# A change to a kernel

A Trainium2 kernel in raw Bass. Each change is traced through the code before it is run; then its result is given, and at the end why.

## The inputs

From the reference program:

~~~python
D_MODEL = 1024
BATCH = 1
SEQ = 256
DEPTH = 2
DEC_BATCH = 8
DEC_SEQ = 1
PAST_LEN = 1024
PAGE_SIZE = 128
HEAD_DIM = 128
ROPE_THETA = 500000.0
EPS = 1e-6
QBLK = 128
NEG = -1e30
N_EVEN = (DEPTH + 1) // 2
N_ODD = DEPTH // 2
A_HEADS = 4
A_QK_DIM = HEAD_DIM // 2
A_WIDTH = A_HEADS * HEAD_DIM
B_HEADS = 4
B_WIDTH = B_HEADS * HEAD_DIM
IDX_HEADS = 4
IDX_DIM = 64
IDX_TOPK = 256
C_HEADS = 4
C_WIDTH = C_HEADS * HEAD_DIM
CMP_BLK = 32
CMP_STRIDE = 16
CMP_HIDDEN = 256
SEL_BLK = 64
N_SEL = 16
C_WINDOW = 512
FORCE_BONUS = 1e4
D_PAIRS = ((128, 1), (512, 4), (2048, 16))
D_HEADS = 4
D_WIDTH = D_HEADS * HEAD_DIM
EVEN_SPLITS = (A_WIDTH, A_WIDTH, A_WIDTH, A_WIDTH, B_WIDTH, HEAD_DIM, HEAD_DIM, B_WIDTH, IDX_HEADS * IDX_DIM, IDX_DIM, IDX_HEADS)
E_EVEN = sum(EVEN_SPLITS)
ODD_SPLITS = (C_WIDTH, HEAD_DIM, HEAD_DIM, HEAD_DIM, HEAD_DIM, HEAD_DIM, HEAD_DIM, 3 * C_HEADS, C_WIDTH) + (D_WIDTH,) * (3 * len(D_PAIRS)) + (D_WIDTH,)
E_ODD = sum(ODD_SPLITS)
~~~

The reference program's inputs, by name, type and shape:

~~~text
x_prompt: float32 [1, 256, 1024]
x_sample: float32 [8, 1, 1024]
cache_a_k: float32 [1, 80, 128, 4, 2, 64]
cache_a_v: float32 [1, 80, 128, 4, 128]
cache_b_k: float32 [1, 80, 128, 128]
cache_b_v: float32 [1, 80, 128, 128]
cache_b_idx: float32 [1, 80, 128, 64]
cache_c_cmp_k: float32 [1, 80, 128, 128]
cache_c_cmp_v: float32 [1, 80, 128, 128]
cache_c_sel_k: float32 [1, 80, 128, 128]
cache_c_sel_v: float32 [1, 80, 128, 128]
state_c_win_k: float32 [1, 8, 512, 128]
state_c_win_v: float32 [1, 8, 512, 128]
state_d_k0: float32 [1, 8, 128, 4, 128]
state_d_v0: float32 [1, 8, 128, 4, 128]
state_d_k1: float32 [1, 8, 512, 4, 128]
state_d_v1: float32 [1, 8, 512, 4, 128]
state_d_k2: float32 [1, 8, 1024, 4, 128]
state_d_v2: float32 [1, 8, 1024, 4, 128]
page_table: int32 [8, 8]
pre_norm: float32 [2, 1024]
post_norm: float32 [2, 1024]
w_in_even: float32 [1, 1024, 3652]
w_out_even: float32 [1, 1024, 1024]
diff_lambda: float32 [1, 4, 64]
w_in_odd: float32 [1, 1024, 6924]
w_out_odd: float32 [1, 1024, 1024]
cmp_pos: float32 [1, 2, 32, 128]
cmp_w1: float32 [1, 2, 32, 128, 256]
cmp_w2: float32 [1, 2, 256, 128]
~~~

## The kernel

This version passes the check below. Parts that the changes do not touch are left out, as marked.

~~~python
import math
from contextlib import ExitStack
import numpy as np
import concourse.bass as bass
from concourse import mybir
F32 = mybir.dt.float32
I32 = mybir.dt.int32
U16 = mybir.dt.uint16
ALU = mybir.AluOpType
ACT = mybir.ActivationFunctionType
AX = mybir.AxisListType
D = 1024
# ... lines 13 to 15 left out
NB = 8
L = 1024
PAGE = 128
ROWS = 8
SUB = PAGE // ROWS
# ... lines 21 to 35 left out
NC_S, NC_P = 63, 15
# ... lines 37 to 42 left out
PLANE = 260
PAIRED_ROWS = NB * CB
X_NEXT = (1, 3, 2)
BATCHES = 8
def compress_jobs():
    jobs = []
    for q in range(BATCHES + 2):
        if q < BATCHES:
# ... lines 51 to 54 left out
JOBS = compress_jobs()
BLK_ORDER = tuple(range(len(JOBS) // 3))
BATCH_AT = {JOBS.index(("A", q, 0, 0)) // 3: q for q in range(BATCHES)}
def compress_steps(kv):
    return [([("strips", kv, BATCH_AT[r] + 2)] if BATCH_AT.get(r, BATCHES) + 2 < BATCHES else [])
            + [("compress", kv, r)] for r in BLK_ORDER]
CONST = {}
def _layout():
    at = 0
    for name, n in (("ident", 128), ("normw", 2 * KT), ("causal1", 256), ("dil1", 768),
                    ("cmp0", 15), ("cmp1", 15), ("cmpok", 2), ("rope", 144), ("ropec", 32), ("ropecp", 32),
                    ("e16", 128), ("bm16", 8), ("sel16", 8), ("same16", 128), ("first16", 1), ("hm32", 4), ("bm32", 8),
                    ("one8", 8), ("fold", 16), ("overlap", 17), ("bonus", 17), ("sub", 1), ("e128", 128), ("bm128", 8)):
# ... lines 68 to 78 left out
    at = N_CONST
# ... lines 80 to 85 left out
def constants():
    c = np.zeros((128, N_CONST + N_SELECT), np.float32)
    def put(name, a):
        at, n = CONST[name] if name in CONST else SELECT[name]
# ... lines 90 to 109 left out
    put("e16", b[:, None] == p[None] // SUB)
    put("bm16", p[:, None] // SUB == b[None])
    put("sel16", p[:, None] == b[None] * SUB)
    put("same16", p[:, None] // SUB == p[None] // SUB)
    put("first16", np.where(p[:, None] % SUB == 0, 0.0, NEG))
# ... lines 115 to 122 left out
    put("sub", p[:, None] % SUB)
# ... lines 124 to 144 left out
CHUNKS = (EVEN_CHUNKS, odd_chunks())
LAST = (len(CHUNKS[0]) - 1, len(CHUNKS[1]) - 1)
# ... lines 147 to 149 left out
    at = 1804
# ... lines 151 to 169 left out
D_PARTS = tuple((g, j) for g in range(3) for j in range(DN[g] // SUB // 4))
D_AT = tuple(sum(DN[:g]) // SUB for g in range(4))
A_KEYS = L // SUB
# ... lines 173 to 175 left out
    return sum(n for _, n in CHUNKS[l][i])
# ... lines 177 to 179 left out
def units_at(order, gap, starts, preps=()):
# ... lines 181 to 185 left out
    if gap in starts:
        order.append(("scores", starts[gap]))
def decode(order, steps, n):
    for _ in range(n):
        order.append(steps.pop(0))
        if steps and steps[0][0] in ("soft", "turn_new", "peak", "exp_sum"):
            order.append(steps.pop(0))
def even_order():
# ... lines 194 to 196 left out
    def product():
        return [("score_a", *products.pop(0))]
    lead = {gap: product() for gap in range(6, 16)}
    inside = {0: ("turn_x", 0, 1), 1: ("turn_x", 0, 2), 7: ("index_scores", 0)}
    gaps = {0: [("xn", 0, 1), ("index",)],
            1: [("decode_rows", 0, 0), ("lam",), ("pos",)],
# ... lines 203 to 205 left out
            5: [("head_weights",), ("cache", 0, 6), keys[1], ("cache", 0, 7), ("strips", 0, 0), ("strips", 0, 1)],
# ... lines 207 to 214 left out
    for gap in range(16):
# ... lines 216 to 218 left out
        ahead = lead.get(gap, [])
# ... lines 220 to 227 left out
        if t and i:
            order.append(("decode_rows", 0, i))
# ... lines 230 to 232 left out
        units_at(order, gap, starts, preps.get(gap, []) + (settled if gap in (13, 15) else []))
# ... lines 234 to 236 left out
        order += gaps.get(gap, [])
    selects = [("select", i) for i in range(len(DIGITS) + 1)]
    def select():
        return [selects.pop(0)] if selects else []
    first = {16: [("combine", 7), ("output", 6), ("prep", 0, 4), ("prep", 0, 5)] + product() + [("gated", 0, LAST[0])],
             17: [("query", "b"), ("probs", 7)],
             18: [("own", "b"), ("output", 7)] + product(),
             20: [("scores", 8)] + product(), 21: [("prep", 0, 6), ("probs", 8), ("scores", 9)], 22: product() + [("new_a",)],
             23: [("output", 8), ("probs", 9), ("scores", 10)], 24: product() + [("own_a",)],
             25: [("output", 9), ("probs", 10), ("scores", 11)], 26: product(),
# ... lines 247 to 249 left out
    for gap in range(16, 32):
        order += first.get(gap, [])
# ... lines 252 to 256 left out
    order += [("strips", 1, 0), ("strips", 1, 1), values.pop(0), values.pop(0), ("gelu", 0, 1)]
    steps = compress_steps(1)
    keys = [("keys", "b", s) for s in range(TILES["b"] + 1)]
    side = {0: [values.pop(0)], 2: [("a_norm", 0)], 4: [("a_norm", 1)], 7: [("second", 0, 0)], 8: [("second", 0, 1)], 10: [("kc_turn",)], 12: [("mixed", 0, 0), ("turn_mix", 0, 0)],
            13: [("spread", "a"), ("kept",)], 14: [("mixed", 0, 1), ("turn_mix", 0, 1), ("a_norm", 2), ("own_mask",)],
            15: [("hid_out", 1, 0), ("hid_out", 1, 1), ("mask_keys", 1), ("soft", "b")]}
    for i in range(16):
        for j in (0, 1):
            order += steps[2 * i + j]
            if 6 <= i < 15 and j:
                order.append(keys.pop(0))
# ... lines 268 to 270 left out
        order += select() + ([values.pop(0)] if values else [])
        order += side.get(i, []) if i not in (2, 4) else []
# ... lines 273 to 281 left out
def odd_order():
    dec = ([("query", "c"), ("cmp_scores",), ("cmp_turn",), ("cmp_values",), ("spread", "cmp"), ("key", "c")]
           + shared("c") + [("key", "w")] + shared("w") + [("own_d",), ("peak", "d"), ("peaks", "d"), ("shift", "d"), ("exp_sum", "d"), ("sums", "d"), ("new_probs", "d")]
# ... lines 285 to 288 left out
    extra = {1: [("decode_rows", 1, 0)],
# ... lines 290 to 299 left out
    for gap in range(30):
        i, t = gap // 2, gap % 2
        if i <= LAST[1]:
# ... lines 303 to 306 left out
            order += [("prep", 1, k) for k in preps.get(gap, ())]
# ... lines 308 to 311 left out
            if t and i:
                order.append(("decode_rows", 1, i))
        elif gap == 2 * LAST[1] + 2:
            order.append(("gated", 1, LAST[1]))
        order += [("prep", 1, middle[gap])] if gap in middle else []
        early, late = take.get(gap, (0, 0))
        decode(order, dec, early)
        order += extra.get(gap, [])
        if gap == 2 * LAST[1] + 1:
# ... lines 321 to 323 left out
        if t and i in GATED[1] and i < LAST[1]:
# ... lines 325 to 333 left out
ORDER = even_order() + odd_order()
# ... lines 335 to 339 left out
        at = self.made % self.banks
# ... lines 341 to 345 left out
        at = self.read % self.banks
# ... lines 347 to 349 left out
def ap(view, *dims, at=0):
    return bass.AP(view.tensor, view.offset + at, [list(view.ap[0])] + [list(d) for d in dims])
def build(nc, ins, outs):
    ctx = ExitStack()
    with ctx:
# ... lines 355 to 357 left out
        def sem(name):
            if name not in sems:
                sems[name] = ctx.enter_context(nc.semaphore(name))
            return sems[name]
        const = sb("const", [128, N_CONST])
        def C(name, rows=128):
# ... lines 364 to 368 left out
        Z = sb("Z", [128, 3 * E_ODD])
# ... lines 370 to 377 left out
        QK = sb("QK", [128, 6, 512])
# ... lines 379 to 385 left out
        found, at = {}, 512
        for name, n in (("high", 65), ("low", 65), ("above", 7 * 65), ("spread_w", 56), ("level", 16), ("cand", 8),
# ... lines 388 to 391 left out
        high, low = found["high"], found["low"]
# ... lines 393 to 426 left out
        index = sb("index", [128, NB], I32)
        index2 = sb("index2", [128, 2, NB], I32)
        index_a = sb("index_a", [128, 2 * NPG], I32)
        pair_sums = sb("pair_sums", [128, 3, 2, PAIRED_ROWS + 1])
# ... lines 431 to 440 left out
        rowsT = Z[:, R0:R0 + 2 * SUB * PLANE]
        Y = [Z[:, R0 + t * D:R0 + (t + 1) * D] for t in range(3)]
        kc_rows = Z[:, R0 + 2 * SUB * PLANE:R0 + 2 * SUB * PLANE + 1024]
# ... lines 444 to 450 left out
        for event in ORDER:
# ... lines 452 to 454 left out
            if event[0] in ("rows", "decode_rows") and event[2] in ROPED[event[1]]:
# ... lines 456 to 461 left out
        def item(name, queue, parts, slot, view, before):
            s = f"{'loaded' if queue == 'sp' else 'gathered'}_{slot}"
            arrived[s] = arrived.get(s, 0) + 16 * len(parts)
# ... lines 465 to 470 left out
        def weights(name, parts, at=None):
# ... lines 472 to 494 left out
        for kv in (0, 1):
            for g in (0, 1):
                src = [ins["cmp_w1"][0, kv, r:r + 8].rearrange("r d h -> d r h") for r in (8 * g, SUB + 8 * g)]
# ... lines 498 to 506 left out
        def d_part(kv, g, j):
            src, step = ins[f"state_d_{kv}{g}"], PAIRS[g][1] * 512
            return [("full", bass.AP(src.tensor, src.offset + 4 * j * step, [[DN[g] // SUB * step, 128], [step, 4], [1, 512]]))]
# ... lines 510 to 544 left out
        first_use, last_use, parts_of, by_products = {}, {}, {}, {}
        for k, event in enumerate(ORDER):
            for name, parts in rows_of(event):
                first_use.setdefault(name, k)
                last_use[name] = k
                parts_of[name] = parts
                by_products[name] = event if event[0] in ("score_a", "score_d") else None
        step_of = {event: k for k, event in enumerate(ORDER)}
        late = [zt[1][t][:, PAIRED:PAIRED + PART] for t in (0, 1)]
        lent = (step_of["values", "b", NB // PER_VALUES["b"] - 1], step_of["decode_rows", 1, 0])
        homes = [dict(slot=f"rows{j}", view=ring[:, (4 + j) * PART:(5 + j) * PART], span=(0, lent[0] + 1), before=[],
                      only=None) for j in (0, 1)]
        homes += [dict(slot=f"again{j}", view=ring[:, (4 + j) * PART:(5 + j) * PART], span=(lent[1], len(ORDER)),
                       before=["win1_0"], only=None, until=lent[1]) for j in (0, 1)]
        homes += [
                 dict(slot="probs", view=PD[:, :], span=(step_of["turn_x", 0, 2], step_of["sums", "a"]),
                      before=["turn_x0"], only=None),
                 dict(slot="heads", view=flat[:, 1024:3072], span=(step_of["scores", 11], step_of["soft", "b"]),
                      before=["heads_read"], only=None),
                 dict(slot="planes", view=Z[:, R0 + 6144:R0 + 6144 + PART], before=["w1s1_1"], only=None,
                      span=(step_of["compress", 1, BLK_ORDER[-1]], step_of["rows", 1, 4, 0])),
                 dict(slot="turned", view=XB[:, 0:PART], before=[f"win0_{LAST[0]}"], only=None,
                      span=(step_of["decode_rows", 0, LAST[0]], step_of["hid_out", 0, 0]))]
        homes += [dict(slot=f"late{t}", view=late[t], span=(step_of["norm_y", 0, 1], step_of["rows", 1, 10, 0]),
                       before=["z_free", "outs0"], only=None) for t in (0, 1)]
        spare_from = step_of["decode_rows", 1, LAST[1] - 1]
        homes += [dict(slot=f"spare{j}", view=ring[:, (2 + j) * PART:(3 + j) * PART], span=(spare_from, len(ORDER)),
                       before=[f"win1_{LAST[1] - 1}"], only=None, until=spare_from) for j in (0, 1)]
        for name in sorted(first_use, key=lambda n: (first_use[n], n)):
            fits = [h for h in homes if h["span"][0] < first_use[name] and last_use[name] < h["span"][1]
                    and (h["only"] is None or (by_products[name] and by_products[name][0] == h["only"]))
                    and h.get("until", -1) < first_use[name]]
            home = min(fits, key=lambda h: max(h.get("until", -1), h["span"][0]))
            home["until"] = last_use[name]
# ... lines 579 to 585 left out
        level, seen, marks, latest = {}, {}, {}, [None, 0]
        def count(s, by=1):
            level[s.name] = level.get(s.name, 0) + by
            latest[:] = [s, level[s.name]]
            return level[s.name]
        def due(who, name, k=1):
            seen[who, name] = seen.get((who, name), 0) + k
            return seen[who, name]
        def mark(name, s, value):
            marks[name] = (s, value)
# ... lines 596 to 599 left out
        release("z_free", sem("z_free"), 1)
        copied = {}
        preps, units, slot_user = {0: [], 1: []}, [], {}
        def prep(l, blocks, rows, slot):
            n = len(preps[0]) + len(preps[1])
            preps[l].append(dict(n=n, blocks=blocks, rows=rows, slot=slot, after=slot_user.get(slot)))
            slot_user[slot] = n
            return slot, n
        def unit(l, **u):
            u["deps"] = sorted(set(u["deps"]))
            units.append(dict(u, l=l))
        sc = HD ** -0.5
        for h in range(H):
            s, n = prep(0, [(t, "qa", ZE["qa"] + 128 * h, 128) for t in (0, 1)]
                        + [(t, "ka", ZE["ka"] + 128 * h, 128) for t in (0, 1)], 128, 3 + h % 2)
            for t in (0, 1):
                nk = 128 * (t + 1)
                unit(0, kind="a", t=t, h=h, nk=nk, maps=2, banks=2, scale=0.125, mask=CAUSAL[t],
                     scores=[(m * 512, QK[64 * m:64 * m + 64, s, t * 128:t * 128 + 128],
# ... lines 619 to 621 left out
        def pair_units(l, kind, qs, v, mask, keyed, made, banks=1):
            ks, kn = keyed
            for h in (0, 2):
                s, n = qs[h // 2]
                for t in (0, 1):
                    nk = 128 * (t + 1)
                    unit(l, kind=kind, t=t, h=h, nk=nk, maps=2, banks=banks, scale=sc, mask=mask[t],
                         scores=[(m * nk, QK[:, s, m * 256 + t * 128:m * 256 + t * 128 + 128],
# ... lines 630 to 642 left out
        for t in (0, 1):
            unit(1, kind="cmp", t=t, h=0, nk=NC_P, maps=4, banks=1, scale=sc, mask=C(f"cmp{t}"),
                 scores=[(h * NC_P, QK[:, qc[h // 2][0], (h % 2) * 256 + t * 128:(h % 2) * 256 + t * 128 + 128],
                          kcTp[:, 0:NC_P]) for h in range(H)],
                 deps=[qc[0][1], qc[1][1]], pmaps=4, kt=1, kw=NC_P, made=None, v=[[VCp[0:NC_P, :]]] * 4)
        for h in range(H):
# ... lines 649 to 651 left out
            for t in (0, 1):
                nk = 128 * (t + 1)
                unit(1, kind="d", t=t, h=h, nk=3 * nk, maps=1, banks=2, scale=sc, mask=DIL[t],
                     scores=[(g * nk, QK[:, s3[g][0], t * 128:t * 128 + 128], QK[:, s3[g][0], 256:256 + nk])
# ... lines 656 to 690 left out
            state(1, f"d_v{g}", paired(g), 512)
        release("outs0", sem("out0"), 16 * len(OUTS[0]))
        def moved(name, n):
            src, dst = ins["state_" + name], outs["s_" + name]
            old, new = src.shape[2], dst.shape[2]
            m = (new - 1) * n // 16
            return [(bass.AP(dst.tensor, dst.offset + b * new * n, [[m, 16], [1, m]]),
                     bass.AP(src.tensor, src.offset + (b * old + old - new + 1) * n, [[m, 16], [1, m]]))
                    for b in range(NB)]
        MOVES = []
        for group in zip(moved("d_k2", 512) + moved("d_v2", 512), moved("d_k0", 512) + moved("d_v0", 512),
                         moved("d_k1", 512) + moved("d_v1", 512), moved("c_win_k", 128) + moved("c_win_v", 128)):
            MOVES += group
        MOVED_AFTER = dict(ak=1, ck=1, cv=1, dk=1, wk=1, wv=2, ak0_0=0, ak0_1=0, rows1_2=4, av7_1=3, bv_1=3, bv_3=4,
                           ck1_1=2, dk0_0=2, dk0_1=2, wk0_1=2, dk2_0=4, dk1_0=2, dk1_1=2, dv0_0=2, dv0_1=2)
        def stream(eng, name, parts):
            slot, before = place[name]
            for last in before:
                eng.wait_ge(*released[last])
            arrived = arrival[name][0]
            if name == "w1p0_0":
                eng.wait_ge(*arrival["win1_0"])
            for part in parts:
                if part[0] == "w":
                    _, src, n, total, at = part
                    eng.dma_start(ap(slot[:, at:at + 1], [total, KT], [1, n]), src).then_inc(arrived, 16)
                elif part[0] == "full":
                    src, at = part[1], part[2] if len(part) > 2 else 0
                    a, b = src.shape[1:]
                    eng.dma_start(ap(slot[:, at:at + 1], [b, a], [1, b]), src).then_inc(arrived, 16)
                elif part[0] == "step":
                    _, cache, k = part
                    rows = bass.AP(cache.tensor, cache.offset, [[2048, cache.shape[1] * 2 * SUB], [1, 2048]])
                    nc.gpsimd.indirect_dma_start(out=slot[:, 0:2048], out_offset=None, in_=rows,
                                                 in_offset=bass.IndirectOffsetOnAxis(ap=index_a[:, k:k + 1], axis=0))\
                        .then_inc(arrived, 16)
                elif part[0] == "half":
                    _, cache, b, half, at, n = part
                    rows = bass.AP(cache.tensor, cache.offset, [[n, cache.shape[1] * 2 * SUB], [1, n]])
                    nc.gpsimd.indirect_dma_start(out=slot[:, at:at + n], out_offset=None, in_=rows,
                                                 in_offset=bass.IndirectOffsetOnAxis(ap=index2[:, half, b:b + 1], axis=0))\
                        .then_inc(arrived, 16)
                else:
                    _, cache, b, at, n = part
                    rows = bass.AP(cache.tensor, cache.offset, [[n, cache.shape[1] * SUB], [1, n]])
                    nc.gpsimd.indirect_dma_start(out=slot[:, at:at + n], out_offset=None, in_=rows,
                                                 in_offset=bass.IndirectOffsetOnAxis(ap=index[:, b:b + 1], axis=0))\
                        .then_inc(arrived, 16)
        def fill(steps):
            for _ in steps:
# ... lines 741 to 746 stand in the diff
            mm = nc.tensor.matmul
            turned, used = {}, [0]
            def tr(out, in_):
                n = in_.shape[0]
                return nc.tensor.transpose(out, in_, C("ident", n)[:, 0:n])
            def roped(name, t):
                pe.wait_ge(sem("roped"), roped_at[name, t])
            def do_index():
                pe.wait_ge(sem("table_ready"), 1)
                pe.wait_ge(O.free, O.claim())
                mm(O.filling[:, 0:16], C("e16", 8), tablef[:, :, :], start=True, stop=True).then_inc(O.full, 1)
            def pos():
                pe.wait_ge(sem("extra_in"), 48)
                pe.wait_ge(T.free, T.claim())
                tr(T.filling[:, 0:64], posr).then_inc(T.full, 1)
            def to_xT(what, view_of, t):
                n = TOK[t][1]
                pe.wait_ge(*what)
                for half in range(2):
                    pe.wait_ge(T.free, T.claim())
                    tp = T.filling
                    for j in range(4):
                        last = tr(tp[:, j * 128:j * 128 + n], view_of(half * 4 + j)[0:n])
                    last.then_inc(T.full, 1)
                turned["x", t] = T.made
            def turn_x(l, t):
                if (l, t) == (0, 0):
                    pe.wait_ge(sem("ident_in"), 16)
                if t == 2:
                    to_xT((sem("xn"), l + 1), lambda k: PD[:, k * 128:(k + 1) * 128], t)
                else:
                    ready = (sem("x_next"), X_NEXT[t]) if l else (sem(f"x_in{t}"), 16)
                    to_xT(ready, lambda k: X[:, t, k * 128:(k + 1) * 128], t)
                if (l, t) == (0, 2):
                    release("turn_x0", T.full, T.made)
            def turn_mix(l, t):
                to_xT((sem("mix"), due("pe", "mix")), lambda k: zt[l][t][:, mixed_from[l][k]:mixed_from[l][k] + 128], t)
            begun = {}
            def begin_rows(t, w, n, steps):
                pe.wait_ge(T.free, turned["x", t] - 1)
                pe.wait_ge(P.free, P.claim())
                for k in range(steps):
                    if k == KT // 2:
                        pe.wait_ge(T.free, turned["x", t])
                    mm(P.filling[:, 0:n], xT[:, k, t * 128:(t + 1) * 128], w[:, k * n:(k + 1) * n],
                       start=k == 0, stop=False)
                begun["rows"] = steps
            def open_rows(l, i, t, steps):
                pe.wait_ge(*arrival[f"win{l}_{i}"])
                begin_rows(t, slot_of(f"win{l}_{i}"), chunk_width(l, i), steps)
# ... lines 797 to 799 left out
            def prompt_rows(t, w, n):
                first = begun.pop("rows", 0)
# ... lines 802 to 822 left out
            def decode_rows(l, i):
# ... lines 824 to 848 left out
            def compress(kv, r):
# ... lines 850 to 854 left out
                for kind, q, j, h in JOBS[3 * r:3 * r + 3]:
                    name, n = f"w1s{kv}_{q // 4}", kv * BATCHES + q + 1
# ... lines 857 to 859 left out
                    first, last = (kind, q, j) == ("A", 0, 0), (kind, q, j) == ("B", BATCHES - 1, 1)
                    if kind == "A":
                        if begins:
                            if q % 4 == 0:
                                pe.wait_ge(*arrival[name])
                            pe.wait_ge(sem("first_sums"), n)
                        dst, rhs = out[:, h * 512:h * 512 + 257], pair_sums[:, q % 3, j, :]
                    elif kind == "B":
                        if begins:
                            pe.wait_ge(sem("second_sums"), n)
                        dst, rhs = out[:, h * 512 + 257:h * 512 + 506], rowsT[:, plane * PLANE + 8:plane * PLANE + 257]
                    else:
                        if begins:
                            pe.wait_ge(sem("weights_apart"), n)
                            if (kv, q) == (0, 0):
                                pe.wait_ge(*marks["softened", 7])
                        odd = (SUB + plane) * PLANE
                        dst, rhs = third[:, h * 256:(h + 1) * 256], rowsT[:, odd:odd + 256]
                        first = (q, j, h) == (0, 0, 0)
                        last = (q, j, h) == (BATCHES - 1, 1, 1)
                    done = mm(dst, w[:, at:at + 128], rhs, start=first, stop=last)
                    if kind == "A" and j + h == 2:
                        done.then_inc(sem("sums_used"), 1)
# ... lines 883 to 918 left out
            def scores(n):
# ... lines 920 to 926 left out
                for c, q, k in u["scores"]:
# ... lines 928 to 932 left out
                if n == 11:
                    release("heads_read", S.full, S.made)
# ... lines 935 to 962 left out
            def index_turn():
# ... lines 964 to 978 left out
                turned["index"] = T.made
            def index_scores(t):
                pe.wait_ge(T.free, turned["index"])
# ... lines 982 to 995 left out
            def query(kind):
# ... lines 997 to 1007 left out
                turned["key", kind] = T.made
            def key(kind):
# ... lines 1010 to 1014 left out
                turned["key", kind] = T.made
            def own(kind):
                w = 64 if kind == "idx" else HD
                bank = own_bank[kind]
                pe.wait_ge(T.free, turned["key", kind])
# ... lines 1020 to 1106 left out
            def values(kind, s):
# ... lines 1108 to 1128 left out
                else:
                    last.then_inc(sem("values_used"), 1)
                    turned["values"] = turned.get("values", 0) + 1
# ... lines 1132 to 1265 left out
            def d_values(g, j):
# ... lines 1267 to 1277 left out
                release(name, sem("dv_used"), D_PARTS.index((g, j)) + 1)
            def d_new_values():
                pe.wait_ge(P.free, copied[1, LAST[1], 2][1])
# ... lines 1281 to 1285 left out
            stages = dict(index=do_index, pos=pos, turn_x=turn_x, turn_mix=turn_mix, open=open_rows, open_out=open_out, rows=rows, decode_rows=decode_rows,
                          out_rows=out_rows, out_decode_rows=out_decode_rows, cache=cache, compress=compress, second=second,
                          kc_turn=kc_turn, prep=do_prep, scores=scores, probs=probs, output=output,
                          index_turn=index_turn, index_scores=index_scores, query=query, key=key, own=own,
# ... lines 1290 to 1294 left out
            for event in ORDER:
# ... lines 1296 to 1298 left out
        def _(eng):
# ... lines 1300 to 1362 left out
            def copy_z(l, i, t):
# ... lines 1364 to 1370 left out
                at, w = GATED[l].get(i, (width, 0))
# ... lines 1372 to 1398 left out
            def decode_rows(l, i):
# ... lines 1400 to 1411 left out
            def gate(l, i):
# ... lines 1413 to 1416 left out
                if level.get("gate_tanh_s"):
# ... lines 1418 to 1451 left out
            def cache(kv, b):
                for rq in range(2):
                    tp = t_arrive()
                    t_copy(ap(rowsT[:, rq * 4 * PLANE + b:rq * 4 * PLANE + b + 1],
                              [PLANE, 4], [8 * PLANE, 4], [NB, 32]),
# ... lines 1457 to 1489 left out
            def do_prep(l, k):
                p = preps[l][k]
                tp = t_arrive()
                if p["after"] is not None:
                    eng.wait_ge(*marks["qk", p["after"]])
                if l and p["slot"] in (4, 5):
                    eng.wait_ge(sem("scored"), n_scored)
                if (l, k) == (0, 0):
                    eng.wait_ge(*marks["index_scores"])
                w = 128 * len(p["blocks"])
                t_copy(QK[0:p["rows"], p["slot"], 0:w], tp[0:p["rows"], 0:w])
            def scores(n):
                u = units[n]
                nk = u["nk"]
                eng.wait_ge(*marks["softened", n])
# ... lines 1505 to 1512 left out
            def probs(n):
                u = units[n]
                blocks = u["pmaps"] * u["kt"]
                for i0 in range(0, blocks, 4):
                    k = min(4, blocks - i0)
                    tp = t_arrive()
                    if i0 == 0 and n:
                        eng.wait_ge(*marks["o", n - 1])
# ... lines 1521 to 1526 left out
            def query(kind):
                w = 64 if kind == "idx" else HD
                tp = t_arrive()
                if asked:
                    eng.wait_ge(*marks["keys_used", asked[-1], TILES[asked[-1]] - 1])
                    eng.wait_ge(*marks["own_used", asked[-1]])
# ... lines 1533 to 1538 left out
            def key(kind):
                tp = t_arrive()
                if kind == "w":
                    eng.wait_ge(*marks["own_used", "c"])
                t_copy(KN[:, :], tp[:, 0:8])
            def keys(kind, s):
                w = 64 if kind == "idx" else HD
                if s < TILES[kind]:
                    for two in range(2):
                        tp = t_arrive()
                        if two == 0 and s:
                            eng.wait_ge(*marks["keys_used", kind, s - 1])
# ... lines 1551 to 1598 left out
            def fold_in():
                tp = t_arrive()
                eng.wait_ge(*marks["qk", kb[1]])
# ... lines 1602 to 1627 left out
            stages = dict(xn=xn, turn_x=turn_x, turn_mix=turn_mix, pos=pos, lam=do_lam, rows=rows,
                          decode_rows=decode_rows, out_rows=out_rows, taken=taken, out_decode_rows=out_decode_rows, norm_y=norm_y,
                          cache=cache,
                          hid_out=hid_out, gelu=gelu, kc_turn=kc_turn, prep=do_prep, scores=scores, probs=probs,
                          index_turn=index_turn, query=query, key=key, keys=keys, soft=soft, turn=turn, turn_new=turn_new, settle=settle, gate=gate, query_a=query_a, query_d=query_d,
                          shift=shift, a_norm=a_norm, fold_in=fold_in, hidden=hidden,
                          key_prompt=key_prompt, cmp_scores=cmp_scores, cmp_turn=cmp_turn)
            for event in ORDER:
# ... lines 1636 to 1638 left out
        def _(eng):
            V = nc.vector
            tt, ts, stt = V.tensor_tensor, V.tensor_scalar, V.scalar_tensor_tensor
            mul, add, sub = ALU.mult, ALU.add, ALU.subtract
            step = sem("dve_chain")
            def wait_own(s, by=1):
                eng.wait_ge(s, count(s, by))
            def rope_of(x, heads, stride, half, table):
# ... lines 1647 to 1657 left out
                tt(lo, lo, ap(RT[0:n, half:half + 1], [w, heads], [1, half]), sub).then_inc(step, 1)
# ... lines 1659 to 1716 left out
            def norm_y(l, t):
                n = TOK[t][1]
                r = norm(t, l if t < 2 else None)
                if t < 2:
# ... lines 1721 to 1725 left out
                    if (l, t) == (0, 1):
                        eng.sem_inc(sem("z_free"), 1)
# ... lines 1728 to 1738 left out
            def do_index():
                eng.wait_ge(O.full, O.arrive())
                at, at_a = RT[:, 0:8], RT[:, 8:16]
                ts(at, O.reading[:, 0:8], float(SUB), C("sub"), mul, add).then_inc(step, 1)
                wait_own(step)
                ts(at_a, O.reading[:, 8:16], 2.0 * SUB, C("sub"), mul, add).then_inc(O.free, 1)
                wait_own(O.free)
                for half in range(2):
                    ts(ap(index_a[:, half:half + 1], [2, NPG]), at_a, float(half * SUB), None, add).then_inc(sem("index"), 1)
                    wait_own(sem("index"))
                V.tensor_copy(index[:, :], at).then_inc(sem("index"), 1)
                wait_own(sem("index"))
                for half in range(2):
                    ts(index2[:, half, :], at, 2.0, float(half), mul, add).then_inc(sem("index"), 1)
                    wait_own(sem("index"))
            def do_lam():
# ... lines 1755 to 1762 left out
                tt(lam[:, 4:5], lam[:, 2:3], lam[:, 3:4], sub).then_inc(step, 1)
# ... lines 1764 to 1770 left out
            def after_copy(l, i, t):
# ... lines 1772 to 1782 left out
                for name, heads, stride, half in ROPED[l].get(i, ()):
                    eng.wait_ge(*marks["z", l, i, t])
# ... lines 1785 to 1794 left out
            def gated(l, i):
# ... lines 1796 to 1803 left out
                if i == LAST[l]:
# ... lines 1805 to 1807 left out
            def decode_rows(l, i):
                after_copy(l, i, 2)
            def scores(n):
# ... lines 1811 to 1813 left out
                if n >= 2:
                    eng.wait_ge(*marks["p", n - 2])
# ... lines 1816 to 1839 left out
            def output(n):
# ... lines 1841 to 1852 left out
                if kind in ("cmp", "sel", "win"):
                    j = ("cmp", "sel", "win").index(kind)
# ... lines 1855 to 1903 left out
            def top_prompt(n):
                for _ in range(n):
                    t, k = top_left.pop(0)
# ... lines 1907 to 1913 left out
            def select(i):
# ... lines 1915 to 1927 left out
                if i and phase > DIGITS[i - 1][0]:
                    scale, below = ((65536.0, low), (4096.0, CK("rank")))[phase - 1]
                    ts(high, high, t, scale, sub, mul).then_inc(step, 1)
# ... lines 1931 to 1943 left out
            def kept():
                t = level_of[:, len(DIGITS) % 2 * 8:len(DIGITS) % 2 * 8 + 1]
                ts(low, high, t, NEG, ALU.is_lt, mul).then_inc(step, 1)
                wait_own(step)
                tt(ap(kept_keys[:, 0:1], [128, ROWS], [8, SEGS], [1, 8]), ap(low[:, 0:1], [1, ROWS], [0, SEGS], [8, 8]),
                   ap(CK("segment")[:, 0:1], [0, ROWS], [1, SEGS], [0, 8]), mul).then_inc(step, 1)
                wait_own(step)
                tt(small[:, 50:51], low[:, 64:65], CK("own_row"), mul).then_inc(sem("kept"), 1)
# ... lines 1952 to 1985 left out
            def index_sum():
# ... lines 1987 to 1992 left out
                V.tensor_copy(low, ap(bits[:, 0:1], [2, 65])).then_inc(step, 1)
# ... lines 1994 to 1998 left out
                for half, top in ((high, 32767.0), (low, 65535.0)):
# ... lines 2000 to 2055 left out
            def spread(kind):
# ... lines 2057 to 2070 left out
                else:
                    j = ("cmp", "c", "w").index(kind)
# ... lines 2073 to 2081 left out
            def score_a(b, half):
# ... lines 2083 to 2085 left out
                if b + half == 0:
                    eng.wait_ge(*marks["query_a"])
# ... lines 2088 to 2116 left out
            def peaks(kind):
                n = 8 if kind == "a" else 4
                eng.wait_ge(DB.full, DB.arrive())
                V.tensor_reduce(dec[0:n, 16:24], ap(DB.reading[0:n, 0:1], [SUB, NB], [1, SUB]), AX.X, ALU.max)\
                    .then_inc(DB.free, 1)
                wait_own(DB.free)
                V.tensor_copy(ap(peak_rows[0:n, 0:1], [SUB, NB], [1, SUB]), ap(dec[0:n, 16:17], [1, NB], [0, SUB]))\
                    .then_inc(sem("peak_rows"), 1)
                wait_own(sem("peak_rows"))
            def shift(kind):
# ... lines 2127 to 2129 left out
                tt(x, x, ap(DB.reading[:, 0:1], [0, k], [1, n]), sub).then_inc(DB.free, 1)
# ... lines 2131 to 2168 left out
                count(sem("pd_pairs" if kind == "a" else "dec_pd"))
            def a_values(b, half):
                if b == NB - 1 and half:
                    head_rows(0, True, S, 2)
            def a_norm(t):
                n = TOK[t][1]
                o, r = zt[0][t][0:n, ZE["qa"]:ZE["qa"] + 512], stat[0:n, 24 + 4 * t:28 + 4 * t]
                for h in range(H):
                    oh = o[:, 128 * h:128 * h + 128]
                    V.tensor_tensor_reduce(out=RT[0:n, 0:128], in0=oh, in1=oh, scale=1.0, scalar=0.0, op0=mul, op1=add,
                                           accum_out=r[:, h:h + 1]).then_inc(step, 1)
                    wait_own(step)
                ts(r, r, 1.0 / HD, EPS, mul, add).then_inc(sem("a_squares"), 1)
                wait_own(sem("a_squares"))
                eng.wait_ge(sem("a_rms"), due("dve", "a_rms"))
                V.reciprocal(r, stat[0:n, 44:48]).then_inc(step, 1)
                wait_own(step)
                ts(r, r, 1.0 - LAM_INIT, None, mul).then_inc(step, 1)
                wait_own(step)
                oh = ap(o[:, 0:1], [128, H], [1, 128])
                tt(oh, oh, ap(r[:, 0:1], [1, H], [0, 128]), mul).then_inc(step, 1)
                wait_own(step)
                g = zt[0][t][0:n, ZE["ga"]:ZE["ga"] + 512]
                tt(g, g, o, mul).then_inc(step, 1)
                wait_own(step)
            def mixed(l, t):
                eng.sem_inc(sem("mix"), 1)
                count(sem("mix"))
            def out_rows(l, c, t):
                if (c, t) == (0, 0):
                    eng.sem_inc(sem("y_free"), 1)
                    mark(("mixed", l), sem("y_free"), l + 1)
                    eng.wait_ge(sem("post_in"), 16 * (l + 1))
                    if l:
                        eng.wait_ge(sem("out0"), 16 * (len(OUTS[0]) + len(OUTS[1])))
                if c == 0:
                    eng.wait_ge(sem("y_squared"), due("dve", "y_squared"))
                    y_weight(l, 0, t)
            def y_weight(l, c, t):
                pp, made = copied["y", l, c, t]
                eng.wait_ge(P.full, made)
                half = slice(c * 512, (c + 1) * 512)
                tt(Y[t][:, half], pp[:, :], NW[:, half], mul).then_inc(sem("y_weighted"), 1)
                wait_own(sem("y_weighted"))
            def mix(t):
                n = TOK[t][1]
                g = zt[1][t][0:n, ZO["gc"]:ZO["gc"] + 512]
                tt(g, g, zt[1][t][0:n, ZO["qc"]:ZO["qc"] + 512], mul).then_inc(step, 1)
                wait_own(step)
            def set_bias(kv):
# ... lines 2219 to 2241 stand in the diff
            def hid_out(kv, h):
                out = copied["hid", kv]
                if h == 0:
                    eng.wait_ge(sem("third_out"), kv + 1)
                    if kv == 0:
                        set_bias(1)
                    tt(bias1[:, kv, :], bias1[:, kv, :], ap(out[:, 256:257], [512, 2]), add).then_inc(step, 1)
                    wait_own(step)
                third = hid2[kv][:, h * 256:(h + 1) * 256]
                for odd, at, n, op in ((0, 0, 32, add), (1, 257, 31, sub)):
                    dst = ap(hid[kv][:, h * 512 + odd:h * 512 + odd + 1], [2, n], [64, NB])
                    last = h + odd == 2
                    signal, by = (P.free, 2) if last else (step, 1)
                    stt(dst, ap(out[:, h * 512 + at:h * 512 + at + 1], [NB, n], [1, NB]), bias1[:, kv, h:h + 1],
                        ap(third[:, 0:1], [NB, n], [1, NB]), add, op).then_inc(signal, by)
                    if last:
                        eng.wait_ge(P.free, marks["hid", kv][1])
                    else:
                        wait_own(signal)
                if h:
                    eng.sem_inc(sem("hid"), 1)
                    count(sem("hid"))
            def gelu(kv, part):
                x, y = (ap(z[kv][:, 0:1], [64, 2 * NB], [1, NC_S]) for z in (hid, hid2))
                (gelu_out if part else gelu_in)([x], [y])
            def second(kv, j):
                eng.wait_ge(O.full, O.arrive())
                o = O.reading
                dst = VC[0:NC_S, 4 * j:4 * j + 4, :] if kv else kc_rows[0:NC_S, j * 512:(j + 1) * 512]
                src = ap(o[0:NC_S, 0:1], [HD, 4], [1, HD]) if kv else o[0:NC_S, :]
                V.tensor_copy(dst, src).then_inc(O.free, 1)
                wait_own(O.free)
                if (kv, j) == (0, 1):
                    rope_of(kc_rows[0:NC_S, 0:1], NB, HD, 16, C("ropec", NC_S))
                    eng.sem_inc(sem("kc_roped"), 1)
            def fold(kv, half):
                eng.wait_ge(O.full, O.arrive())
                o = O.reading
                part = PT[:, 512:512 + CH]
                if half == 0:
                    V.tensor_copy(part, o[:, 0:CH]).then_inc(O.free, 1)
                    wait_own(O.free)
                else:
                    tt(part, part, o[:, 0:CH], add).then_inc(O.free, 1)
                    wait_own(O.free)
                    eng.sem_inc(sem("hid_partials"), 1)
            def hidden(kv):
                hx, x2 = [BM[:, 0:NC_P], BM[:, 16:16 + NC_P]], [BM[:, 32:32 + NC_P], BM[:, 48:48 + NC_P]]
                gelu_in(hx, x2)
                gelu_out(hx, x2)
# ... lines 2292 to 2299 left out
            def score_d(g, j):
# ... lines 2301 to 2303 left out
                eng.wait_ge(*marks["query_d", g])
# ... lines 2305 to 2358 left out
            stages = dict(xn=xn, norm_y=norm_y, table=table_rows, index=do_index, lam=do_lam, rows=rows, decode_rows=decode_rows,
                          gated=gated, scores=scores, combine=combine, output=output, index_scores=index_scores,
# ... lines 2361 to 2364 left out
                          pos=pos, strips=strips, hid_out=hid_out, out_rows=out_rows, mix=mix, gelu=gelu, second=second, fold=fold, hidden=hidden,
                          second_prompt=second_prompt, score_d=score_d, new_d=new_d, cmp_scores=cmp_scores, cmp_turn=cmp_turn,
                          cmp_values=cmp_values, d_new_values=d_new_values)
            for event in ORDER:
# ... lines 2369 to 2371 left out
        def _(sp):
# ... lines 2373 to 2376 left out
            for name, queue, parts in items:
# ... lines 2378 to 2381 left out
                    load_norm(NWP, "pre_norm", 0, "pre_in", 8)
                    page = ins["page_table"]
                    sp.dma_start(table[:, 0, :], bass.AP(page.tensor, page.offset, [[1, NPG], [NPG, NB]]),
                                 allow_slow_non_contiguous=True).then_inc(sem("table_in"), 16)
                    sp.dma_start(table[:, 1, :], page).then_inc(sem("table_in"), 16)
                    sp.dma_start(const[:, EARLY_CONST:N_CONST], ins["const"][:, EARLY_CONST:N_CONST]).then_inc(sem("const_in"), 16)
                if name == "win0_1":
                    sp.dma_start(W2[:, :, :, :].rearrange("p k h d -> p (k h) d"),
                                 ins["cmp_w2"][0].rearrange("k (h p) d -> p (k h) d", p=128)).then_inc(sem("extra_in"), 16)
                    sp.dma_start(posr, ins["cmp_pos"][0].rearrange("k r d -> (k r) d")).then_inc(sem("extra_in"), 16)
                    sp.dma_start(lamr, bass.AP(ins["diff_lambda"].tensor, ins["diff_lambda"].offset, [[0, 128], [1, 256]]))\
                        .then_inc(sem("extra_in"), 16)
                    sp.dma_start(found["consts"], ins["const"][:, N_CONST:N_CONST + N_SELECT]).then_inc(sem("select_in"), 16)
                if name == "w1s0_1":
                    sp.wait_ge(sem("z_done"), 1)
                    for out, src in OUTS[0]:
                        sp.dma_start(out, src).then_inc(sem("out0"), 16)
                if name == "wout0_0":
                    sp.wait_ge(*marks["keys_used", "b", TILES["b"] - 1])
                    load_norm(NW[:, :], "post_norm", 0, "post_in")
                if name == "wout0_1":
                    sp.wait_ge(*marks["mixed", 0])
                    load_norm(NWP, "pre_norm", 1, "pre_in", 8)
                if name == "win1_12":
                    sp.wait_ge(sem("roped"), n_roped)
                    for out, src in OUTS[1][0:EARLY1]:
                        sp.dma_start(out, src).then_inc(sem("out0"), 16)
                if name == "wout1_1":
                    sp.wait_ge(*marks["keys_used", "w", TILES["w"] - 1])
                    load_norm(NW[:, :], "post_norm", 1, "post_in")
                    sp.wait_ge(sem("z_done"), 2)
                    for out, src in OUTS[1][EARLY1:]:
                        sp.dma_start(out, src).then_inc(sem("out0"), 16)
            for t, c in ((0, 0), (0, 1), (2, 0), (1, 0), (1, 1)):
                sp.wait_ge(*marks["x_done", 1, t, c])
                if t == 2:
                    sp.dma_start(outs["y_sample"].rearrange("b o d -> b (o d)"), X[0:8, 2, :]).then_inc(sem("out1"), 16)
                else:
                    sp.dma_start(outs["y_prompt"][0, t * 128:(t + 1) * 128, c * 512:(c + 1) * 512],
                                 X[:, t, c * 512:(c + 1) * 512]).then_inc(sem("out1"), 16)
            sp.wait_ge(sem("out1"), 80)
            sp.wait_ge(sem("out0"), 16 * (len(OUTS[0]) + len(OUTS[1])))
            sp.wait_ge(sem("moved"), 16 * len(MOVES))
        @block.gpsimd
        def _(pool):
            pool.wait_ge(sem("index"), 5)
            moves = list(MOVES)
            def weights_apart(kv, q):
                w = slot_of(f"w1s{kv}_{q // 4}")
# ... lines 2431 to 2447 stand in the diff
                    stream(pool, name, parts)
                    for _ in range(MOVED_AFTER.get(name, MOVED_AFTER.get(name[:2], 0))):
                        if moves:
                            dst, src = moves.pop(0)
                            pool.dma_start(dst, src).then_inc(sem("moved"), 16)
            apart_until(len(ORDER))
            for dst, src in moves:
                pool.dma_start(dst, src).then_inc(sem("moved"), 16)
NAMES = ("x_prompt", "x_sample", "cache_a_k", "cache_a_v", "cache_b_k", "cache_b_v", "cache_b_idx",
         "cache_c_cmp_k", "cache_c_cmp_v", "cache_c_sel_k", "cache_c_sel_v", "state_c_win_k", "state_c_win_v",
         "state_d_k0", "state_d_v0", "state_d_k1", "state_d_v1", "state_d_k2", "state_d_v2", "page_table",
         "pre_norm", "post_norm", "w_in_even", "w_out_even", "diff_lambda", "w_in_odd", "w_out_odd", "cmp_pos",
         "cmp_w1", "cmp_w2")
def out_shapes():
    seq, dec = 256, NB
    o = [("y_prompt", (1, seq, D)), ("y_sample", (dec, 1, D))]
    for tag, n, t in (("p_", 1, seq), ("s_", dec, 1)):
        even = [("a_k", (1, n, t, H, 2, 64)), ("a_v", (1, n, t, H, HD)), ("b_k", (1, n, t, HD)),
                ("b_v", (1, n, t, HD)), ("b_idx", (1, n, t, 64))]
        o += [(tag + a, s) for a, s in even]
    def odd(tag, n, t, win, ds):
        r = [(tag + a, (1, n, t, HD)) for a in ("c_cmp_k", "c_cmp_v", "c_sel_k", "c_sel_v")]
        r += [(tag + a, (1, n, win, HD)) for a in ("c_win_k", "c_win_v")]
        for g, w in enumerate(ds):
            r += [(tag + f"d_{kv}{g}", (1, n, w, H, HD)) for kv in "kv"]
        return r
    p_even = [x for x in o if x[0].startswith("p_")]
    s_even = [x for x in o if x[0].startswith("s_")]
    head = o[:2]
    p_odd = odd("p_", 1, seq, min(WIN, seq), [min(w, seq) for w, _ in PAIRS])
    s_odd = odd("s_", dec, 1, WIN, [min(w, DW[g] + 1) for g, (w, _) in enumerate(PAIRS)])
    return head + p_even + p_odd + s_even + s_odd
def kernel(**inputs):
    import concourse.bacc as bacc
    from concourse.bass_utils import run_bass_kernel_spmd
    nc = bacc.Bacc("TRN2", target_bir_lowering=False, num_devices=1, dynamic_dma_scratch_size=8192)
    arrays, ins, outs = {}, {}, {}
    for name in NAMES + ("const",):
        if name == "const":
            a, at = constants(), CONST["normw"][0]
            a[:, at:at + 2 * KT] = inputs["pre_norm"].reshape(2, KT, 128).transpose(2, 0, 1).reshape(128, 2 * KT)
        else:
            a = np.ascontiguousarray(inputs[name])
        arrays[f"in_{name}"] = a
        ins[name] = nc.dram_tensor(f"in_{name}", a.shape, mybir.dt.from_np(a.dtype), kind="ExternalInput").ap()
    shapes = out_shapes()
    for name, shape in shapes:
        outs[name] = nc.dram_tensor(f"out_{name}", shape, F32, kind="ExternalOutput").ap()
    build(nc, ins, outs)
    r = run_bass_kernel_spmd(nc, [arrays], core_ids=[0])
    return tuple(r.results[0][f"out_{name}"] for name, _ in shapes)
~~~

## The check

Each version is built for the chip and then run in the instruction-level simulator with its race detector on. The run must end, and the outputs must be finite and agree with the reference within bounds. A version can fail by a data race, a semaphore race, a deadlock, NaN or inf, wrong values, a read of memory that it has not written, or a refusal by the build. The simulator fills memory that was never written with NaN and refuses most reads of bytes that still belong to an earlier tile.

## Change 1, to the kernel above

~~~diff
--- before.py
+++ after.py
@@ -741,6 +741,10 @@
                 pass
         mixed_from = ([ZE["ga"], ZE["ga"] + 128, ZE["ga"] + 256, ZE["ga"] + 384] + [ZE["gb"] + 128 * h for h in range(4)],
                       [ZO["gc"] + 128 * h for h in range(4)] + [z_of("gd", h) for h in range(4)])
+        def even_strips(q, at, n):
+            return ap(rowsT[:, 2 * q * PLANE + at:2 * q * PLANE + at + 1], [PLANE, 2], [1, n])
+        def odd_strips(q, n):
+            return ap(rowsT[:, (SUB + 2 * q) * PLANE:(SUB + 2 * q) * PLANE + 1], [PLANE, 2], [1, n])
         block = ctx.enter_context(nc.Block())
         @block.tensor
         def _(pe):
@@ -2219,23 +2223,13 @@
                 up, low = posT[:, kv * CB:kv * CB + SUB], posT[:, kv * CB + SUB:kv * CB + CB]
                 V.tensor_copy(ap(rowsT[:, 256:257], [PLANE, SUB]), low).then_inc(step, 1)
                 wait_own(step)
-                tt(ap(rowsT[:, SUB * PLANE + 256:SUB * PLANE + 257], [PLANE, SUB]), up, low, sub).then_inc(step, 1)
-                wait_own(step)
+                tt(ap(rowsT[:, SUB * PLANE + 256:SUB * PLANE + 257], [PLANE, SUB]), up, low, sub).then_inc(sem("bias_set"), 1)
+                wait_own(sem("bias_set"))
             def pos():
                 eng.wait_ge(*marks["posT"])
                 set_bias(0)
-            def even_strips(q, at, n):
-                return ap(rowsT[:, 2 * q * PLANE + at:2 * q * PLANE + at + 1], [PLANE, 2], [1, n])
-            def odd_strips(q, n):
-                return ap(rowsT[:, (SUB + 2 * q) * PLANE:(SUB + 2 * q) * PLANE + 1], [PLANE, 2], [1, n])
             def strips(kv, q):
-                if q == 0:
-                    eng.wait_ge(*marks["rows", kv])
-                n = kv * BATCHES + q
-                if n >= 3:
-                    eng.wait_ge(sem("sums_used"), n - 2)
-                tt(pair_sums[:, q % 3, :, :], even_strips(q, 0, 257), odd_strips(q, 257), add).then_inc(sem("first_sums"), 1)
-                wait_own(sem("first_sums"))
+                eng.wait_ge(sem("first_sums"), kv * BATCHES + q + 1)
                 x = even_strips(q, NB, 248)
                 tt(x, x, odd_strips(q, 248), add).then_inc(sem("second_sums"), 1)
                 wait_own(sem("second_sums"))
@@ -2431,17 +2425,28 @@
                 upper, lower = (w[:, at + 2 * q % 8 * CH:at + 2 * q % 8 * CH + 2 * CH] for at in (0, PART))
                 pool.wait_ge(sem("sums_used"), kv * BATCHES + q + 1)
                 nc.gpsimd.tensor_tensor(upper, lower, upper, ALU.subtract).then_inc(sem("weights_apart"), 1)
-            apart = [(kv, q) for kv in (0, 1) for q in range(BATCHES)]
+            def first_sums(kv, q):
+                n = kv * BATCHES + q
+                if q == 0:
+                    pool.wait_ge(sem("bias_set"), kv + 1)
+                    pool.wait_ge(*marks["rows", kv])
+                if n >= 3:
+                    pool.wait_ge(sem("sums_used"), n - 2)
+                nc.gpsimd.tensor_tensor(pair_sums[:, q % 3, :, :], even_strips(q, 0, 257), odd_strips(q, 257), ALU.add)\
+                    .then_inc(sem("first_sums"), 1)
+            apart = sorted([(step_of["compress", kv, JOBS.index(("A", q, 1, 1)) // 3], weights_apart, kv, q)
+                            for kv in (0, 1) for q in range(BATCHES)]
+                           + [(step_of["strips", kv, q], first_sums, kv, q) for kv in (0, 1) for q in range(BATCHES)],
+                           key=lambda x: x[0])
             def apart_until(freed):
-                while apart:
-                    kv, q = apart[0]
-                    if step_of["compress", kv, JOBS.index(("A", q, 1, 1)) // 3] >= freed:
-                        return
-                    weights_apart(*apart.pop(0))
+                while apart and apart[0][0] < freed:
+                    _, work, kv, q = apart.pop(0)
+                    work(kv, q)
             freed = -1
+            others = {"turn_x0": -1, "heads_read": step_of["scores", 11], f"win0_{LAST[0]}": step_of["decode_rows", 0, LAST[0]]}
             for name, queue, parts in items:
                 if queue == "pool":
-                    freed = max([freed] + [last_use.get(n, len(ORDER) if n.startswith(("w1s1", "win1", "z_free")) else -1)
+                    freed = max([freed] + [last_use.get(n, others.get(n, len(ORDER)))
                                            for n in place[name][1]])
                     freed = len(ORDER) if name == "w1p0_0" else freed
                     apart_until(freed)
~~~

### Trace

1. The diff, in order.
 - `even_strips` and `odd_strips` move from the vector block to build scope (views of `rowsT`).
 - `set_bias` ends on a new semaphore `bias_set` instead of `step`.
 - `strips` on VectorE loses its waits on `marks["rows", kv]` and `sums_used`, and the add into `pair_sums`. It now waits on `first_sums`.
 - A Pool function `first_sums` does that add.
 - `apart` becomes a list of two kinds of work sorted by step.
 - `freed` uses the table `others`, with default `len(ORDER)`.

2. Names and operands. `even_strips` needs `rowsT`, `ap` and `PLANE`, all defined before the blocks. `pair_sums[:, q % 3, :, :]` is [128, 2, 257], since `PAIRED_ROWS` is 8·32 = 256, as "257" in the PE's slice confirms. Both inputs are `[PLANE, 2], [1, 257]`, also [128, 2, 257]. All three are SBUF, and the Trainium skill's GPSIMD page bars only PSUM operands. `rowsT` and `pair_sums` show no PSUM origin. `first_sums(0, 7)` reads even planes 14 and 15 and odd planes 30 and 31; the last column is 31·260 + 256 = 8316, inside 8320. The operands are legal.

3. Who writes the bytes that Pool reads? Columns 0 to 255 come from `cache` on the scalar engine, closed by `pool.wait_ge(*marks["rows", kv])`. Column 256 comes from `set_bias`, formerly ordered on VectorE by `wait_own(step)`, now crossing engines. It writes the low half first, then `wait_own(step)`, then the odd planes with `bias_set`. So `bias_set` at 1 covers both writes for kv = 0. The second call, `set_bias(1)` in `hid_out(0, 0)`, raises it to 2, and Pool waits `kv + 1`. Only these two calls increment it, so no other increment can meet the wait. Later q rely on Pool having passed that wait in program order.

4. The removed waits on VectorE. `strips` overwrites even columns 8 to 255 in place. Its new wait is `first_sums >= kv * BATCHES + q + 1`: 1 for (0,0), 5 for (0,4), 16 for (1,7). Pool increments on completion once per call, in (kv, q) order, so the value names the right batch. The scalar copies are ordered through Pool's `marks["rows", kv]` wait. Could Pool's next call collide with the in-place add? `first_sums(q+1)` reads planes 2q+2, 2q+3 while VectorE writes 2q, 2q+1. They are disjoint.

5. Reuse of `pair_sums`. For n = 3, slot 0, `sums_used >= 1` means batch 0's A products are through `j + h == 2`, the last of its four matmuls. For n = 7, slot 1, the wait is 5, covering n = 4. At the turn, n = 8 has q = 0 and slot 0, last held by n = 6, but the wait is only 6, which covers n up to 5. Is n = 6 still being read? `bias_set >= 2` comes from `hid_out(0, 0)` after `third_out`, set when compression for kv = 0 is over, and the rows for kv = 1 replace planes which those matmuls read. The exact increment of `third_out` is left out, but VectorE also reads `copied["hid", 0]`, the finished A and B sums, in the same event. For n = 9, slot 1 was last n = 7: Pool is already past that wait. For n = 10, slot 2 was n = 5, and the wait is 8. For n = 11 the slot is 0, last n = 8, and the wait is 9. The turn holds.

6. Other readers and writers. PE waits `first_sums >= n` with n = q + 1 before A, unchanged. Writes of `rowsT` after kv = 0 must follow Pool's reads. PE consumed each `first_sums`, so any writer ordered after those matmuls is ordered after Pool. VectorE has itself waited on all eight before `set_bias(1)`. No Pool instruction reads what another Pool instruction wrote into a different core's partitions: `weights_apart` touches weight slots, `first_sums` touches rows and sums.

7. Pool order as a deadlock question. The sort is by step. `strips(kv, q)` precedes the compress event where A of batch q − 2 begins, and waits on batch n − 3 at most. `weights_apart(q)` waits on `sums_used` q + 1, reached at its compress event; A of batch q needs `first_sums(q)`, whose strips event is earlier and so is earlier in the list. D needs older `weights_apart`. The last `weights_apart(0, 7)` precedes `first_sums(1, 0)`, because kv = 1's strips follow in `order += [("strips", 1, 0), ("strips", 1, 1), ...`. No cycle appears between the two kinds.

8. Pool work against gathers. A gather waits for a release at some step r; `apart_until(freed)` issues all work with step below r first, which VectorE and PE need to reach r. Conversely, work at s < r needs gathers first used before s. A home is taken only where `h["span"][0] < first_use[name]` and `until < first_use`, so the blocked gather itself is used after r. If `items` follows use or release, the needed ones are earlier; the lines that build `items` are left out.

9. The table `others`. `turn_x0` at −1: `turn_x(0, 2)` sits in gap 0, before `strips(0, 0)` in gap 5, so no work precedes it. `heads_read` now gives the step of `scores` 11, where PE releases it, so strips and compress events before it are issued. `win0_LAST` gives `decode_rows(0, LAST)`, matching the home's span. `z_free`, `outs0`, `w1s1_1`, `win1_*` get `len(ORDER)`: those homes open at `compress(1, last)` or later, after every strips event of kv = 1, and all their gathers are used later still. A different name formerly −1 would now drain all the work early; every printed `before` list is covered.

10. Remaining counters. `first_sums` is no longer counted in `level`, but both consumers use literal values. `latest` after `strips` is still `second_sums`. The sort key is `x[0]`, so functions are never compared.

11. Weighing. The riskiest new access is Pool's read of column 256 together with its write of slot 0 at n = 8; `pool.wait_ge(sem("bias_set"), kv + 1)` closes both. The remaining doubt is a deadlock through item order or an unlisted slot name, which the printed lines do not show. The forecast is that the version passes.

Verdict before the run: it passes the check (chance of passing: 82 in 100).

### Result

The version passed the check. It also gave the right result on a Trainium2 chip.

## Why change 1 passed

A near version deadlocked:

~~~text
DeadlockException: Deadlock detected!
simulate(): machine quiescent with 26 timeline(s) still parked — deadlock:
  Core 0: PE waits for DVE, DVE waits for PL, PL waits for PE.
  Core 0: PE is stuck at I-1118 (Matmult, kernel.py:963): O_free (Sem107) is 10 and must be >= 11. DVE I-6200 (TensorTensor, kernel.py:1877) would add 1, but comes 3 instructions after I-6195, where DVE is stuck; 62 more instructions would add to it.
  Core 0: DVE is stuck at I-6195 (TensorTensor, kernel.py:2234): first_sums (Sem138) is 6 and must be >= 7. PL I-8084 (TensorTensor, kernel.py:24
~~~

From that version to this one:

~~~diff
--- before.py
+++ after.py
@@ -2444,7 +2444,8 @@
                     work(kv, q)
             freed = -1
+            others = {"turn_x0": -1, "heads_read": step_of["scores", 11], f"win0_{LAST[0]}": step_of["decode_rows", 0, LAST[0]]}
             for name, queue, parts in items:
                 if queue == "pool":
-                    freed = max([freed] + [last_use.get(n, len(ORDER) if n.startswith(("w1s1", "win1", "z_free")) else -1)
+                    freed = max([freed] + [last_use.get(n, others.get(n, len(ORDER)))
                                            for n in place[name][1]])
                     freed = len(ORDER) if name == "w1p0_0" else freed
~~~

Pool issues its work in program order, so a `first_sums` add that sits behind a blocked gather cannot start. Before each gather, `apart_until(freed)` issues every add whose step is below `freed`. The risk is a value of `freed` lower than the step at which the gather's wait is released.

In the near version, `heads_read` and `win0_{LAST[0]}`, unless the latter is in `last_use`, fall to -1, which leaves `freed` at its earlier value. `heads_read` is released only at `scores(11)`, by PE (`release("heads_read", S.full, S.made)`). Its message closes the ring: PE waits for DVE, and DVE waits for `first_sums` to be at least 7 while it is 6, which is the add of `strips(0, 6)`. PL waits for PE. The printed text breaks off before PL's wait, so `heads_read` is likely but not named.

The table `others` raises `freed` to the step of `scores(11)`, the printed release, for `heads_read`, and to the step of `decode_rows(0, LAST[0])`, where the span of its home opens, for `win0_{LAST[0]}`. Other unlisted names get `len(ORDER)`. The rule comes from the code and the message: an in-order queue must not place a wait ahead of work that the wait's release needs. The slot turn at n = 8 is also held: `weights_apart(0, 7)` waits for `sums_used` 8 on Pool before `first_sums(1, 0)`.

The trace in hindsight. Steps 8 and 9 decided it: work below the release step is issued first, and `others` gives `heads_read` the step of `scores(11)`.

Step 9 has one slip: "`turn_x(0, 2)` sits in gap 0". The printed key in `inside` is 1, `1: ("turn_x", 0, 2)`. It still precedes `strips(0, 0)` in gap 5, so the conclusion stands. Step 6 gives PE's wait as "n = q + 1", which holds for kv = 0 only; the printed line is `n = kv * BATCHES + q + 1`, which matches Pool's count for both values of kv.

Step 5 leaned on the left-out increment of `third_out`. The printed wait in `weights_apart(0, 7)`, `sums_used` at 8, covers n = 6 and n = 7 by itself, and step 7 gives the order. Step 8 leaned on the left-out lines that build `items`; the pass settles its deadlock doubt for this version.

To carry over. When compute work moves onto a queue that also issues gathers with waits, check for every name a gather can wait on that the work needed to reach its release is issued ahead of it, including names that fall to a default value.
